# A change to a kernel

A Trainium2 kernel in raw Bass. Each change is traced through the code before it is run; then its result is given, and at the end why.

## The inputs

From the reference program:

~~~python
D_MODEL = 1024
BATCH = 1
SEQ = 256
DEPTH = 1
ATTN_HEADS = 8
ATTN_KV_HEADS = 2
ATTN_GROUP = ATTN_HEADS // ATTN_KV_HEADS
ATTN_HEAD_DIM = 64
ATTN_WIDTH = ATTN_HEADS * ATTN_HEAD_DIM
KV_WIDTH = ATTN_KV_HEADS * ATTN_HEAD_DIM
WINDOW = 128
ATTN_BLOCK = 128
HGRN_HEADS = 4
HGRN_DK = 128
HGRN_DV = 128
HGRN_WIDTH = HGRN_HEADS * HGRN_DK
HGRN_V_WIDTH = HGRN_HEADS * HGRN_DV
HGRN_CHUNK = 32
N_BRANCHES = 2
IN_WIDTH = ATTN_WIDTH + 2 * KV_WIDTH + 2 * HGRN_WIDTH + 2 * HGRN_V_WIDTH + N_BRANCHES * D_MODEL
PEER_HEADS = 8
PEER_N_KEYS = 128
PEER_N_EXPERTS = PEER_N_KEYS * PEER_N_KEYS
PEER_KEY_DIM = 128
PEER_TOPK = 16
PEER_TOKEN_BLOCK = 128
EPS = 1e-6
MASK_VALUE = -1e30
N_MEM = 256
D_MIX = D_MODEL
D_A = D_MIX // 4
D_B = D_MIX // 4
D_C = D_MIX // 2
H_A = 4
H_B = 4
H_C = 4
DH_A = D_A // H_A
DH_B = D_B // H_B
DH_C = D_C // H_C
CHUNK = 128
CONV_B = 31
CONV_C = 4
CONV_F = 3
N_XHEADS = 4
DH_X = D_MODEL // N_XHEADS
D_FF = ((8 * D_MODEL // 3 + 255) // 256) * 256
def setup_inputs(seed=0):
    out = dict(first_inputs(seed))
    for name, value in second_inputs(seed + 1).items():
        if name != "x":
            out[name + "_2"] = value
    return out
def setup_inputs(seed=0):
    import zlib
    import numpy as np
    out = dict(_drawn_inputs(seed))
    spreads = {}
    factors = {'hgrn_lb_logits': 3.351,
     'norm_mix_g_2': 2.989,
     'b_igate_2': 64.0,
     'ln_a_g_2': 8.0,
     'ln_a_b_2': 8.0,
     'conv_b_b_2': 4.061,
     'gn_b_g_2': 8.0,
     'gn_b_b_2': 8.0,
     'conv_c_b_2': 3.574,
     'hn_c_g_2': 7.824,
     'skip_c_2': 8.0,
     'norm_x_g_2': 8.0,
     'norm_mem_g_2': 8.0,
     'norm_ffn_g_2': 11.962,
     'conv_f_b_2': 17.227,
     'final_g_2': 7.844}
    for name, (base, spread) in spreads.items():
        noise = np.random.default_rng([zlib.crc32(name.encode()), seed]).standard_normal(out[name].shape)
        drawn = base * np.exp(spread * noise) if base else spread * noise
        out[name] = __import__('jax').numpy.asarray(drawn.astype(out[name].dtype))
    for name, factor in factors.items():
        out[name] = (out[name] * factor).astype(out[name].dtype)
    return out
~~~

## The kernel

This version passes the check below. Parts that the changes do not touch are left out, as marked.

~~~python
from contextlib import ExitStack
import numpy as np
import concourse.bass as bass
from concourse import mybir
ALU = mybir.AluOpType
ACT = mybir.ActivationFunctionType
F32 = mybir.dt.float32
F32R = mybir.dt.float32r
BF16 = mybir.dt.bfloat16
F16 = mybir.dt.float16
U32 = mybir.dt.uint32
I32 = mybir.dt.int32
AX = mybir.AxisListType.X
P = 128
D = 1024
T = 256
TB = 2
KD = D // P
# ... lines 19 to 28 left out
STREAMS = [
    ("w_in_t", 18),
# ... lines 31 to 35 left out
    ("w_pq", 16),
# ... lines 37 to 48 left out
    ("w_up", 44),
# ... lines 50 to 73 left out
BASE, NU = {}, 0
for _name, _k in STREAMS:
    BASE[_name] = NU
    NU += _k
def pair_table():
    stages = [
        ("w_in_t", 0, 18, 2, "ev_act"), ("w_in_g", 0, 16, 2, "ev_act"), ("w_ap", 0, 4, 1, "ev_dve"),
        ("w_hp", 0, 4, 1, "ev_dve"), ("w_pq", 0, 16, 2, "ev_act"), ("u", 0, 128, 2, "ev_act"),
        ("w_xk", 0, 6, 2, "ev_act"), ("w2_t", 0, 8, 2, "ev_act"), ("w2_o", 0, 4, 2, "ev_act"),
        ("w2_v", 0, 2, 2, "ev_act"), ("w2_u", 0, 2, 2, "ev_act"), ("w_xk2", 0, 2, 2, "ev_act"),
        ("w_xq", 0, 8, 2, "ev_act"), ("w_up", 0, 44, 2, "ev_dve"),
    ]
    last, freed, first, n = [], [], {}, {"ev_act": 0, "ev_dve": 0}
    for name, a, b, size, by in stages:
        first[name] = len(last)
# ... lines 89 to 92 left out
    return last, freed, first
PAIR_LAST, PAIR_FREED, PAIR = pair_table()
def on_pool(i):
# ... lines 96 to 98 left out
    if slot == BASE["w_xk"] or i in (1, BASE["w_pq"] + 1, BASE["w_up"] + 1):
        return True
    return BASE["w2_t"] + 6 <= slot < BASE["w2_t"] + 14
def low_table():
    out, n = [], {"lo_dve": 0, "lo_pool": 0}
    for i in range(NU):
        by = "lo_pool" if on_pool(i) else "lo_dve"
        n[by] += 1
        out.append((by, n[by]))
    return out
LOW = low_table()
UNITS = [(name, i) for name, k in STREAMS for i in range(k)]
ACC0 = {name: i + 1 for i, name in enumerate(("w_in_hi", "w_out", "v", "w2_out", "w_xo", "w_down"))}
ACC1 = {name: i + 1 for i, name in enumerate(("w_out", "v", "w2_out", "w_xo", "w_down"))}
B_TAPS = (2, 0, 3, 0, 6, 7, 7, 6)
U1_STEPS = (1,) * 13 + (2,)
SEMS = """
hi lo_dve lo_pool w acc0 acc1 ev_act ev_dve
n_sq n_sum n_rstd n_scaled n_tr n_hi n_lo r_add final half
lb_dve lb_act at_bias at_pe at_act at_dve hi_ev hg_pe hg_act hg_dve mg_sum mg_hi mg_lo
sc_pe sc_act rt_pe rt_act rt_dve g_og g_pe g_mul ca_hi ca_lo
# ... lines 120 to 126 stand in the diff
        self.sem, self.n = sem, 0
    def __call__(self, ins):
        self.n += 1
        return ins.then_inc(self.sem, 1)
class Side:
    def __init__(self):
        self.lists, self.marks = [[], [], [], []], set()
    def step(self, n=1):
        for _ in range(n):
            for z in self.lists:
                went = False
                while z and not went:
                    try:
                        next(z[0])
                        went = True
                    except StopIteration:
                        z.pop(0)
    def drain(self):
        while any(self.lists):
            self.step()
# ... lines 147 to 149 left out
def build(nc, x, mem, wdram, keep_d, con0_d, con1_d, con2_d, keys_d, w2c_d, gf_d, gf2_d, out):
    ctx = ExitStack()
    with ctx:
        def sb(name, n, dt=F32, c=ctx):
            return c.enter_context(nc.sbuf_tensor(name, [P, n], dt))
        def sem(name):
            return ctx.enter_context(nc.semaphore(name))
        banks = [ctx.enter_context(nc.psum_tensor(f"bank{i}", [P, 512], F32)) for i in range(8)]
        raw = [sb(f"raw{i}", UNIT) for i in range(NRAW)]
        whi = [sb(f"whi{i}", UNIT, F32R) for i in range(NSPL)]
        wlo = [sb(f"wlo{i}", UNIT, F32R) for i in range(NSPL)]
        keep = sb("keep", NKEEP)
        xres = sb("xres", 2048)
        hTh = sb("hTh", 2048, F32R)
        hTl = sb("hTl", 2048, F32R)
        small = sb("small", 256)
        with ExitStack() as c:
            iT = sb("iT", 3 * T, c=c)
        with ExitStack() as c:
            wgp = (sb("wgh", 8 * 36, F32R, c), sb("wgl", 8 * 36, F32R, c))
        oh1 = sb("oh1", OB * P, F16)
        og_eq = sb("og_eq", OB * 64, F16)
        og = sb("og", 2 * OB * 64, F16)
        gate2 = sb("gate2", 2 * T, F16)
# ... lines 174 to 179 stand in the diff
            R1 = (sb("R1h", 4096, F32R, c), sb("R1l", 4096, F32R, c))
        with ExitStack() as c:
            A2 = sb("A2", 32768, c=c)
        with ExitStack() as c:
            R3 = (sb("R3h", 4096, F32R, c), sb("R3l", 4096, F32R, c))
            A3 = sb("A3", 24576, c=c)
        A4 = sb("A4", 8192)
        R4 = (sb("R4h", 5632, F32R), sb("R4l", 5632, F32R))
        s = {n: sem(f"s_{n}") for n in SEMS}
        s_raw = [sem(f"s_raw{i}") for i in range(NRAW)]
        s_in, s_in2, s_keep, s_con0, s_con1, s_con2, s_keys, s_w2c, s_gf, s_gf2, s_mem, s_out = (
            sem(n) for n in ("s_in", "s_in2", "s_keep", "s_con0", "s_con1", "s_con2", "s_keys", "s_w2c", "s_gf", "s_gf2",
                             "s_mem", "s_out"))
        def pick(tile, at, table):
            def f(name, a=0, b=None):
                o, n = table[name]
                return tile[:, at + o + a:at + o + (n if b is None else b)]
            return f
        def t3(ap, a):
            return ap.rearrange("p (a b) -> p a b", a=a)
# ... lines 200 to 215 left out
        hTv = (t3(hTh[:, :], KD), t3(hTl[:, :], KD))
# ... lines 217 to 223 left out
        scr = a1(5632, 2048)
# ... lines 225 to 250 left out
        eb = scr[:, 1024:2048]
        yo = scr[:, 0:1024]
# ... lines 253 to 294 left out
        scr3 = a3(4096, 2048)
# ... lines 296 to 334 left out
        xs = A4[:, 2048:4096]
# ... lines 336 to 341 left out
        def W(i):
            return whi[i % NSPL][:, :], wlo[i % NSPL][:, :]
        def pe_program(e):
            free = [None] * 8
            side = Side()
            pair = [0]
            def use(b):
                if free[b]:
                    e.wait_ge(*free[b])
                free[b] = None
            def mm(o, l, r, st=True, sp_=True):
                return e.matmul(o, l, r, start=st, stop=sp_, skip_group_check=True)
            def three(o, a, b, start, stop):
                mm(o, a[0], b[0], start, False)
                mm(o, a[0], b[1], False, False)
                return mm(o, a[1], b[0], False, stop)
            def tr(o, i):
                k = i.shape[0]
                return e.transpose(o, i, ident[0:k, 0:k])
            def unit(i):
# ... lines 362 to 369 stand in the diff
                        e.wait_ge(s["n_scaled"], 8 * j + 4 * b + k2 + 1)
                        for kk in range(2):
                            ins = tr(banks[bks[k2]][:, (kk * 2 + b) * P:(kk * 2 + b + 1) * P],
                                     src[:, b * D + (2 * k2 + kk) * P:b * D + (2 * k2 + kk + 1) * P])
# ... lines 374 to 381 stand in the diff
                    i = u0 + u
                    wv = [z.rearrange("p (n k c) -> p n k c", n=per, k=K) for z in unit(i)]
                    for j in range(per):
                        n = u * per + j
                        q = pair[0]
                        bk = 4 + q % 3
                        if n % 2 == 0:
                            use(bk)
                        for k in range(K):
                            if n == 0 and first:
                                first(k)
                            ins = three(banks[bk][:, (n % 2) * 256:(n % 2 + 1) * 256], [z[:, j, k, :] for z in wv],
                                        [z[:, k, :] for z in src], k == 0, k == K - 1)
                        if n % 2:
                            by, n_ev = PAIR_FREED[q]
                            free[bk] = (s[by], n_ev)
                            pair[0] += 1
                    ins.then_inc(s["w"], 1)
                    if after:
                        after(u)
                    side.step(steps[(i + 1) % len(steps)])
            def lin_A(u0, src, K, N, bks, ready, pair=True):
                per, nh = UNIT // N, N // 512
                def block(u, b, wv, half=None):
                    for kk in range(per):
                        k = u * per + kk
                        for h in range(nh) if half is None else (half,):
                            if k == 0:
                                use(bks[b * nh + h])
                            ins = three(banks[bks[b * nh + h]][:, :], [z[:, k, b * P:(b + 1) * P] for z in src],
# ... lines 412 to 437 left out
            def attention(blk):
# ... lines 439 to 441 left out
                for h2 in range(4):
                    use(h2)
                    pb = t3(banks[h2][:, :], 2)
                    for q in range(2):
                        h = 2 * h2 + q
                        kv, j = h // 4, h % 4
                        ins = mm(pb[:, q, 0:nk], aqT[64 * kv:64 * kv + 64, j, blk * P:(blk + 1) * P],
# ... lines 449 to 451 left out
                for _ in range(5):
                    yield
                for kv in range(2):
                    for a in range(blk + 1):
                        g = kv * (blk + 1) + a
                        e.wait_ge(s["at_dve"], d0 + 6)
                        use(g)
# ... lines 459 to 465 left out
                use(bo)
                po = banks[bo]
                for kv in range(2):
                    for j in range(4):
                        for a in range(blk + 1):
                            ins = mm(po[64 * kv:64 * kv + 64, j * P:(j + 1) * P],
# ... lines 472 to 475 left out
            def hgrn():
# ... lines 477 to 482 left out
                for b in range(TB):
                    use(b)
# ... lines 485 to 488 left out
                for b in range(TB):
                    use(2 + b)
                    for h in range(4):
                        ins = mm(banks[2 + b][:, h * P:(h + 1) * P], h_kinv[:, h * T + b * P:h * T + (b + 1) * P],
# ... lines 493 to 498 left out
                for n in range(7):
                    b, r = n // 4, 32 * (n % 4)
                    use(n % 4)
                    for h in range(4):
                        ins = mm(banks[n % 4][:, h * P:(h + 1) * P], kdT[r:r + 32, b, h, :], hiv[r:r + 32, b, h, :])
# ... lines 504 to 507 left out
                for h in range(4):
                    bk = (3, 0, 1, 2)[h]
                    use(bk)
                    pb = banks[bk]
                    for b in range(TB):
                        mm(pb[:, b * P:(b + 1) * P], hiv[:, b, h, :], AT[:, b, h, :], b == 0, False)
                    for n in range(1, 8):
                        ins = mm(pb[:, n * 32:(n + 1) * 32], hSv[:, h, n, :],
                                 q_s[:, h * T + n * 32:h * T + n * 32 + 32], False, n == 7)
                    ins.then_inc(s["hg_pe"], 1)
                    free[bk] = (s["hg_dve"], 20 + h)
# ... lines 519 to 521 left out
                for h2 in range(2):
                    bk = (3, 0)[h2]
                    use(bk)
                    mm(banks[bk][:, :], C1("mean128"), h_sq[:, h2 * 512:(h2 + 1) * 512]).then_inc(s["hg_pe"], 1)
                    free[bk] = (s["hg_dve"], 24 + h2)
                yield
                yield
            def routing(b):
                for _ in range(29):
                    yield
                e.wait_ge(s["rt_dve"], 4 * b + 2)
                use(b)
# ... lines 534 to 538 left out
            def gates(half):
                o1 = t4(oh1[:, :], OP, P)
                o2 = og[:, :].rearrange("p (m j i r) -> p m j i r", m=OP, j=2, r=2)
                for g in range(T // OB):
                    G = 32 * half + g
                    bk = gate_bank(half, g)
                    yield
                    e.wait_ge(s["g_og"], G + 1)
                    use(bk)
                    for q in range(OB):
                        for j in range(2):
                            ins = mm(banks[bk][:, q * 64:(q + 1) * 64], o1[:, q // 2, :, q % 2], o2[:, q // 2, j, :, q % 2],
                                     j == 0, j == 1)
                    ins.then_inc(s["g_pe"], 1)
                    free[bk] = (s["g_mul"], G + 1)
                    yield
            def mem_norm():
                for _ in range(4 + 2 + 2):
                    yield
                norm_pe(2, mscr, (4, 5, 6, 7))
                yield
                for _ in range(4):
                    yield
            def bridge():
                yield
# ... lines 564 to 570 stand in the diff
                use(0)
                for k in range(KD):
                    ins = three(banks[0][0:36, 0:256], [z[:, 36 * k:36 * k + 36] for z in wgp],
                                [z[:, k, :] for z in hTv], k == 0, k == KD - 1)
                ins.then_inc(s["gr_pe"], 1)
                free[0] = (s["gr_dve"], 1)
                for _ in range(7):
                    yield
                e.wait_ge(s["gr_dve"], 5)
                e.wait_ge(s["gr_act"], 4)
                use(1)
                for c in range(2):
                    tr(banks[1][:, c * 4:c * 4 + 4], Rr[:, c * P:(c + 1) * P])
                    tr(banks[1][:, 8 + c * 4:12 + c * 4], emm[:, c * P:(c + 1) * P])
                tr(banks[1][:, 16:20], t0[:, P:T]).then_inc(s["gr_pe"], 1)
                free[1] = (s["gr_dve"], 6)
                yield
            def mixer_a():
                yield
                yield
                e.wait_ge(s["ma_dve"], 4)
                e.wait_ge(s["wsT"], 4)
                use(7)
                for h in range(4):
                    for b in range(TB):
                        o = (h // 2) * 256 + b * P
                        ins = mm(banks[7][64 * (h % 2):64 * (h % 2) + 64, o:o + P],
# ... lines 598 to 603 left out
            def mixer_b():
                yield
                for _ in B_TAPS:
# ... lines 607 to 609 left out
                use(7)
                mm(banks[7][:, :], C2("mean64"), conv_o).then_inc(s["mb_pe"], 1)
# ... lines 612 to 614 left out
                use(7)
                mm(banks[7][:, :], C2("mean64"), conv_p).then_inc(s["mb_pe"], 1)
                free[7] = (s["mb_dve"], 4)
                for _ in range(5):
# ... lines 619 to 621 left out
            def mixer_c():
                for _ in range(6):
# ... lines 624 to 626 left out
                for q in range(2):
                    for j in range(2):
                        use(2 * q + j)
                        for i in range(2):
                            ins = mm(banks[2 * q + j][:, i * 256:(i + 1) * 256], wc[:, q, 2 * j + i, :],
# ... lines 632 to 635 left out
                for b in range(TB):
                    use(b)
                    for h in range(4):
                        ins = mm(banks[b][:, h * P:(h + 1) * P], xcT[:, h, b * P:(b + 1) * P], wc[:, 2, h, :])
                    ins.then_inc(s["mc_pe"], 1)
                    free[b] = (s["mc_act"], 9 + b)
                use(2)
                for h in range(4):
                    ins = mm(banks[2][:, h * P:(h + 1) * P], xcv[:, h, 0:P], wc[:, 1, h, :])
# ... lines 645 to 647 left out
                for j in range(2):
                    e.wait_ge(s["mc_act"], 8)
                    use(j)
                    for h in (2 * j, 2 * j + 1):
                        for c in range(2):
                            o = (h % 2) * 256 + c * P
                            ins = mm(banks[j][:, o:o + P], kTm[:, h, c * P:(c + 1) * P], qTm[:, h, c * P:(c + 1) * P])
# ... lines 655 to 657 left out
                for j in range(2):
                    use(2 + j)
                    mm(banks[2 + j][:, :], identb, maskb, True, False)
                    for h in (2 * j, 2 * j + 1):
                        ins = mm(banks[2 + j][:, (h % 2) * 256:(h % 2) * 256 + 256], C2("sel", h * P, (h + 1) * P)[0:4, :],
# ... lines 663 to 667 left out
                for j in range(2):
                    e.wait_ge(s["hd_act"], 6 + 2 * j)
                    use(2 + j)
                    for h in (2 * j, 2 * j + 1):
                        ins = mm(banks[2 + j][:, (h % 2) * 129:(h % 2) * 129 + 129], ksc[:, h, :], vn1[:, 0, h, :])
# ... lines 673 to 675 left out
                for h in range(4):
                    e.wait_ge(s["hd_dve"], h // 2 + 1)
                    e.wait_ge(s["hd_act"], 9 + h // 2)
                    use(h)
                    for c in range(2):
                        mm(banks[h][:, 129 * c:129 * c + 129], Em[:, h, c, :], vn1[:, c, h, :])
                    mm(banks[h][:, 258:387], qTm[:, h, P:T], cn[:, h, :]).then_inc(s["hd_pe"], 1)
                    free[h] = (s["hd_act"], 15 + h)
                for _ in range(4):
                    yield
                for j in range(2):
                    e.wait_ge(s["hd_act"], 16 + 2 * j)
                    e.wait_ge(s["hd_dve"], 10 + 2 * j)
                    use(2 + j)
# ... lines 690 to 699 left out
            def cross():
                for h2 in range(2):
                    while pair[0] - PAIR["w_xq"] < 2 * (h2 + 1):
                        yield
                    for b in range(TB):
                        e.wait_ge(s["ev_act"], PAIR_FREED[PAIR["w_xq"] + 2 * h2 + 1][1])
                        use(b)
                        pb = t3(banks[b][:, :], 2)
                        for q in range(2):
                            for k in range(2):
                                ins = mm(pb[:, q, :], qT2[:, 2 * (2 * h2 + q) + k, b * P:(b + 1) * P],
# ... lines 711 to 714 left out
                    for b in range(TB):
                        e.wait_ge(s["cr_dve"], 6 * h2 + 2 * b + 2)
                        use(2 + b)
                        for a in range(2):
                            for q in range(2):
                                ins = tr(banks[2 + b][:, (2 * a + q) * P:(2 * a + q + 1) * P],
                                         p2[:, 2 * h2 + b, q, a * P:(a + 1) * P])
                        ins.then_inc(s["cr_pe"], 1)
                        free[2 + b] = (s["cr_act"], 6 * h2 + 3 + b)
                    yield
                    for i in range(2):
                        h = 2 * h2 + i
                        e.wait_ge(s["cr_act"], 6 * h2 + 4)
                        use(i)
                        for j in range(2):
                            for a in range(2):
                                ins = mm(banks[i][:, j * 256:(j + 1) * 256],
                                         v2[:, a * D + (2 * h + j) * P:a * D + (2 * h + j + 1) * P],
                                         pT2[:, a, h, :], a == 0, a == 1)
                        ins.then_inc(s["cr_pe"], 1)
# ... lines 735 to 743 stand in the diff
            wv = [t3(z, KD) for z in unit(i)]
            for k in range(KD):
                ins = three(banks[6][:, 0:256], [z[:, k, :] for z in wv], [z[:, k, :] for z in hTv], k == 0, k == KD - 1)
            ins.then_inc(s["w"], 1)
            wv = [t3(z, KD) for z in unit(i + 1)]
            for b in range(TB):
                for k in range(KD):
                    ins = three(banks[6][:, 256 + b * P:256 + (b + 1) * P], [z[:, k, b * P:(b + 1) * P] for z in hTv],
                                [z[:, k, :] for z in wv], k == 0, k == KD - 1)
            ins.then_inc(s["w"], 1)
            free[6] = (s["ev_act"], 3)
            pair[0] += 1
            side.lists[0] += [attention(0), attention(1)]
            lin_T(BASE["w_in_t"] + 6, 12, hTv, KD)
            lin_A(BASE["w_in_hi"], hTv, KD, 512, (4, 5), lambda k: None)
            free[4], free[5] = (s["hi_ev"], 1), (s["hi_ev"], 2)
            side.drain()
            side.lists[0].append(hgrn())
            side.step()
            lin_T(BASE["w_in_g"], 16, hTv, KD)
            e.wait_ge(s["at_dve"], 14)
            lin_T(BASE["w_ap"], 4, yaT, 4)
            side.drain()
            e.wait_ge(s["hg_dve"], 27)
            lin_T(BASE["w_hp"], 4, yhT, 4)
# ... lines 769 to 776 stand in the diff
                for g in range(4):
                    use(g)
                    for q in range(4):
                        ins = mm(banks[g][:, q * P:(q + 1) * P], qT[:, 4 * g + q, b * P:(b + 1) * P],
                                 keys[:, (4 * g + q) * P:(4 * g + q + 1) * P])
                    ins.then_inc(s["sc_pe"], 1)
                    free[g] = (s["sc_act"], 4 * b + g + 1)
            side.lists[0] += [routing(0), routing(1)]
            lin_T(BASE["u"], 62, hTv, KD, steps=U1_STEPS)
            side.drain()
            side.lists[0] += [gates(0), gates(1)]
            lin_T(BASE["u"] + 62, 66, hTv, KD)
            for i in range(4):
                use(i)
            for n in range(128):
                if n == 62:
                    side.drain()
                if n == 126:
                    continue
                both = [n] if n < 126 else [126, 127]
                wv = [unit(BASE["v"] + m) for m in both]
# ... lines 798 to 823 left out
            lin_T(BASE["w_xk"], 6, mT, KD, lambda k: e.wait_ge(s["n_lo"], 24) if k == 0 else None)
            e.wait_ge(s_con2, 16)
            side.drain()
            lin_T(BASE["w2_t"], 2, hTv, KD, normed(3))
            side.lists[2].append(gate_rows())
            lin_T(BASE["w2_t"] + 2, 2, hTv, KD)
            side.lists[0].append(mixer_b())
            side.lists[1].append(mixer_c())
            lin_T(BASE["w2_t"] + 4, 8, hTv, KD)
            bv = 4 + pair[0] % 3
            use(bv)
            for i in range(2):
                wv = [t3(z, 4) for z in unit(BASE["w2_v"] + i)]
                for b in range(TB):
                    for k in range(4):
                        ins = three(banks[bv][:, b * 256:(b + 1) * 256], [z[:, 4 * i + k, b * P:(b + 1) * P] for z in hTv],
# ... lines 840 to 848 left out
            lin_T(BASE["w2_u"], 2, hTv, KD)
            for i in range(2):
                bks = ((4, 5), (6, 7))[i]
                lin_A(BASE["w_xv"] + 4 * i, mT, KD, 512, bks, lambda k: None, False)
                for b in range(TB):
                    free[bks[b]] = (s["xv_ev"], 2 * i + b + 1)
            def mixed(k):
                j = k // 2
                side.until(("y_a", "y_b", "y_c0", "y_c1")[j])
                e.wait_ge(s[("ma_dve", "mb_dve", "hd_dve", "hd_dve")[j]], (8, 6, 15, 16)[j])
            lin_A(BASE["w2_out"], yT, KD, D, (4, 5, 6, 7), mixed)
            for i in range(4):
                free[4 + i] = (s["r_add"], 8 + i + 1)
            side.drain()
            def norm_x():
                norm_pe(4, xs2)
                yield
            side.lists[0].append(norm_x())
            lin_T(BASE["w_xk2"], 2, mT, KD)
            side.drain()
            side.lists[0].append(cross())
            lin_T(BASE["w_xq"], 8, hTv, KD, normed(4))
            def head_ready(k):
                h = k // 2
                side.until(f"o{h}")
                e.wait_ge(s["cr_dve"], 6 * (h // 2) + 5 + h % 2)
# ... lines 875 to 882 stand in the diff
            pair = [0]
            own = Own(s["own_act"])
            def act(o, i, func, **kw):
                return e.activation(o, i, func, **kw)
            def hi(i):
                if i >= NU:
                    return
                e.wait_ge(s_raw[i % NRAW], 16 * (i // NRAW + 1))
                if i >= NSPL:
                    e.wait_ge(s["w"], i - NSPL + 1)
                act(W(i)[0], raw[i % NRAW][:, :], ACT.Copy).then_inc(s["hi"], 1)
            def squares(src, scratch, b, h):
                o = b * D + h * 512
                act(scratch[:, o:o + 512], src[:, o:o + 512], ACT.Square, scale=float(D ** -0.5),
                    accum_out=small[:, 4 * b + h:4 * b + h + 1]).then_inc(s["n_sq"], 1)
            def residual_squares(r, scratch, blocks=range(TB)):
                for b in blocks:
                    for h in range(2):
                        e.wait_ge(s["r_add"], 4 * r + 2 * b + h + 1)
                        squares(xres, scratch, b, h)
            def norm_hi(j, gname, dst, k2, bks=(0, 1, 2, 3)):
                e.wait_ge(s["n_tr"], 8 * j + 4 + k2 + 1)
                for kk in range(2):
                    k = 2 * k2 + kk
                    act(dst[0][:, k, :], banks[bks[k2]][:, kk * 256:(kk + 1) * 256], ACT.Copy,
                        scale=K_(gname, k, k + 1)).then_inc(s["n_hi"], 1)
            def lin_T(u0, units, evict, after=None, per=1, steps=(1,)):
                for u in range(units):
                    i = u0 + u
                    hi(i + 2)
                    if (u + 1) * per % 2 == 0:
                        q = pair[0]
                        e.wait_ge(s["w"], i + 1)
                        evict((u + 1) * per - 2, t3(banks[4 + q % 3][:, :], 2))
                        pair[0] += 1
                    if after:
                        after(u)
                    side.step(steps[(i + 1) % len(steps)])
# ... lines 921 to 954 left out
            def hgrn():
                e.wait_ge(s["hg_dve"], 4)
                act(scr[:, 0:1024], f_s, ACT.Ln).then_inc(s["hg_act"], 1)
# ... lines 958 to 962 left out
                act(decay.unsqueeze(2), bl, ACT.Exp).then_inc(s["hg_act"], 1)
# ... lines 964 to 987 left out
            def routing(b):
                for _ in range(21):
# ... lines 990 to 993 left out
                for _ in range(8):
# ... lines 995 to 1002 left out
            def mem_norm():
# ... lines 1004 to 1009 left out
                for _ in range(4):
# ... lines 1011 to 1015 left out
            def bridge():
                for b in range(TB):
                    residual_squares(1, scr3, (b,))
                    yield
                for b in range(TB):
                    for h in range(2):
                        e.wait_ge(s["final"], 2 * b + h + 1)
                        squares(xres, scr3, b, h)
                    yield
                yield
                for k2 in range(4):
                    norm_hi(3, "g_mix2", hTv, k2)
# ... lines 1028 to 1042 left out
            def mixer_a():
                for _ in range(4):
# ... lines 1045 to 1049 left out
            def mixer_b():
                yield
                for _ in B_TAPS:
# ... lines 1053 to 1074 left out
            def mixer_c():
                for _ in range(3):
# ... lines 1077 to 1126 left out
                for _ in range(3):
# ... lines 1128 to 1160 left out
            for b, landed in enumerate([s_in, s_in2]):
                e.wait_ge(landed, 16)
                for h in range(2):
                    squares(xres, scr, b, h)
            e.wait_ge(s_keep, 16)
            hi(0)
            norm_hi(0, "g_mix", hTv, 0)
            hi(1)
            for k2 in range(1, 4):
                norm_hi(0, "g_mix", hTv, k2)
            e.wait_ge(s["lb_dve"], 1)
            act(lbs[:, 12:20], lbs[:, 4:12], ACT.Exp).then_inc(s["lb_act"], 1)
            lin_T(BASE["w_in_t"], 4, copy_to(aqT))
            hi(BASE["w_in_t"] + 6)
            hi(BASE["w_in_t"] + 7)
            e.wait_ge(s["w"], BASE["w_in_t"] + 6)
# ... lines 1177 to 1183 left out
            lin_T(BASE["w_in_t"] + 6, 12, take_in)
# ... lines 1185 to 1204 left out
            residual_squares(0, scr)
            hi(BASE["w_pq"] + 1)
            for k2 in range(4):
                norm_hi(1, "g_ffn", hTv, k2)
            lin_T(BASE["w_pq"], 16, copy_to(qT))
# ... lines 1210 to 1276 left out
            def norm_x():
                for k2 in range(4):
                    norm_hi(4, "g_x2", hTv, k2)
# ... lines 1280 to 1286 left out
            residual_squares(3, xs)
            hi(BASE["w_up"] + 1)
            for k2 in range(4):
                norm_hi(5, "g_ffn2", hTv, k2)
# ... lines 1291 to 1307 left out
            lin_T(BASE["w_up"], 44, ffn_copy, ffn_rest)
# ... lines 1309 to 1311 left out
            residual_squares(4, xs)
        def dve_program(e):
            side = Side()
            pair = [0]
            own = Own(s["own_dve"])
# ... lines 1317 to 1335 left out
            def scaled(r, src, dst, b, part=range(4)):
                e.wait_ge(s["n_rstd"], 2 * r + b + 1)
                for c in part:
                    o = b * D + c * 256
                    ts(dst[:, o:o + 256], src[:, o:o + 256], small[:, 4 * b + 2:4 * b + 3], None, ALU.mult
                       ).then_inc(s["n_scaled"], 1)
            def norm_scale(r, src, dst, b):
                rms_sum(r, b)
                scaled(r, src, dst, b)
            def norm_lo(j, gname, dst, k2, bks=(0, 1, 2, 3)):
                e.wait_ge(s["n_hi"], 8 * j + 2 * k2 + 2)
                for kk in range(2):
                    k = 2 * k2 + kk
                    stt(dst[1][:, k, :], banks[bks[k2]][:, kk * 256:(kk + 1) * 256], K_(gname, k, k + 1),
                        dst[0][:, k, :].bitcast(F32), ALU.mult, ALU.subtract).then_inc(s["n_lo"], 1)
# ... lines 1351 to 1371 left out
            def lin_T(u0, units, evict=None, before=None, per=1, steps=(1,)):
                for u in range(units):
                    i = u0 + u
                    lo(i + 2)
                    if before:
                        before(u)
                    if (u + 1) * per % 2 == 0:
                        q = pair[0]
                        if evict:
                            e.wait_ge(s["w"], i + 1)
                            evict((u + 1) * per - 2, t3(banks[4 + q % 3][:, :], 2))
                        pair[0] += 1
                    side.step(steps[(i + 1) % len(steps)])
# ... lines 1385 to 1392 left out
            def conv(dst, src, w, taps):
                own(ts(dst, src, w(taps - 1), None, ALU.mult))
                for j in range(taps - 1):
                    z = taps - 1 - j
                    again()
                    ins = stt(dst[:, z:T], src[:, 0:T - z], w(j), dst[:, z:T], ALU.mult, ALU.add)
# ... lines 1399 to 1401 left out
            def attention(blk):
# ... lines 1403 to 1426 left out
                tt(Ev, Ev, rc.unsqueeze(2).to_broadcast([P, 8, nk]), ALU.mult).then_inc(s["at_dve"], 1)
# ... lines 1428 to 1435 left out
            def hgrn():
# ... lines 1437 to 1443 left out
                e.tensor_tensor_scan(h_b, C1("reset"), scr[:, 0:1024], 0.0, ALU.mult, ALU.add).then_inc(s["hg_dve"], 1)
# ... lines 1445 to 1447 left out
                tt(h_kd.rearrange("p (n c) -> p n c", c=32), bl.to_broadcast([P, 32, 32]),
# ... lines 1449 to 1462 left out
                for b in range(TB):
                    e.wait_ge(s["hg_pe"], 3 + b)
                    e.copy_predicated(AT[:, b], C1("hmask").bitcast(I32).unsqueeze(1).to_broadcast([P, 4, P]),
# ... lines 1466 to 1499 left out
            def top16(src, work, vals, idxs, n, per):
                again()
                for j in range(n):
                    ins = e.max(vals[:, j, 0:8], src[:, j, :])
# ... lines 1504 to 1508 left out
                for j in range(n):
                    ins = e.match_replace(work[:, j, :], vals[:, j, 0:8], src[:, j, :], -3e38)
# ... lines 1511 to 1522 left out
                for j in range(n):
                    e.max_index(idxs[:, j, 0:8], vals[:, j, 0:8], src[:, j, :])
# ... lines 1525 to 1529 left out
            def routing(b):
# ... lines 1531 to 1542 left out
                own(tt(t4(cand, 8, 16), vv[:, :, 0, :].unsqueeze(3).to_broadcast(shape),
                       v2p.unsqueeze(2).to_broadcast(shape), ALU.add))
# ... lines 1545 to 1554 left out
                tt(t3(bex, 8), bv, bv[:, :, 0:1].to_broadcast([P, 8, 16]), ALU.subtract).then_inc(s["rt_dve"], 1)
                yield
                for q in range(2):
# ... lines 1558 to 1560 left out
                    for g in range(4):
                        own(tt(t4(banks[g][:, :], 2, 16), ps[:, 2 * g:2 * g + 2, :].unsqueeze(3).to_broadcast(part),
                               banks[7][:, 0:16].unsqueeze(1).unsqueeze(1).to_broadcast(part), ALU.is_equal))
                    again()
                    for g in range(4):
                        own(tt(t4(oh2[:, g * 512:(g + 1) * 512], 2, 16), t4(banks[g][:, :], 2, 16),
                               iv[:, 2 * g:2 * g + 2, q, :].unsqueeze(2).to_broadcast(part), ALU.mult))
# ... lines 1568 to 1576 left out
                tt(t3(bex, 8), t3(bex, 8), scw[:, 392:400].unsqueeze(2).to_broadcast([P, 8, 16]), ALU.mult
                   ).then_inc(s["rt_dve"], 1)
                for _ in range(3):
# ... lines 1580 to 1594 left out
            def gates(half):
# ... lines 1596 to 1600 left out
                def build(g):
# ... lines 1602 to 1606 left out
                    tt(o1, io.unsqueeze(1).to_broadcast(shape), rows.unsqueeze(2).to_broadcast(shape), ALU.is_equal)
# ... lines 1608 to 1610 left out
                    own(tt(eq, io[:, lo64:lo64 + 64, :].unsqueeze(1).to_broadcast(shape),
                           cols_.unsqueeze(2).to_broadcast(shape), ALU.is_equal))
                    shape = [P, OP, 2, 64, 2]
                    again()
                    tt(o2, eq.unsqueeze(2).to_broadcast(shape),
                       gv[:, t // 2:t // 2 + OP, :, :].unsqueeze(3).to_broadcast(shape), ALU.mult).then_inc(s["g_og"], 1)
# ... lines 1617 to 1635 left out
            def mem_norm():
                for _ in range(4):
# ... lines 1638 to 1648 left out
            def bridge():
# ... lines 1650 to 1657 left out
                scaled(4, xres, scr3, 0)
                rms_sum(4, 1)
                yield
                scaled(4, xres, scr3, 1)
                yield
                yield
                for k2 in range(4):
                    norm_lo(3, "g_mix2", hTv, k2)
# ... lines 1666 to 1743 left out
            def mixer_b():
# ... lines 1745 to 1777 left out
                for _ in range(4):
# ... lines 1779 to 1788 left out
            def mixer_c():
# ... lines 1790 to 1812 left out
                for _ in range(6):
# ... lines 1814 to 1830 left out
                own(e.tensor_copy(dn[:, 4:8].unsqueeze(2), comb[:, :, P:P + 1]))
# ... lines 1832 to 1876 left out
            def cross():
                for h2 in range(2):
                    while pair[0] - PAIR["w_xq"] < 2 * (h2 + 1):
                        yield
                    for b in range(TB):
# ... lines 1882 to 1890 left out
                        tt(p2[:, g, :, :], p2[:, g, :, :], rc.unsqueeze(2).to_broadcast([P, 2, 256]), ALU.mult
# ... lines 1892 to 1903 left out
            scaled(0, xres, scr, 0, (0, 1))
            e.wait_ge(s_in2, 16)
            rms_sum(0, 1)
            scaled(0, xres, scr, 0, (2, 3))
            scaled(0, xres, scr, 1)
            lo(0)
            e.wait_ge(s_keep, 16)
            for k2 in range(4):
                norm_lo(0, "g_mix", hTv, k2)
# ... lines 1913 to 1927 left out
            lin_T(BASE["w_in_t"], 4)
            lo(BASE["w_in_t"] + 6)
            lo(BASE["w_in_t"] + 7)
            pair[0] += 1
            side.lists[0] += [attention(0), attention(1)]
            lin_T(BASE["w_in_t"] + 6, 12)
            lin_A(BASE["w_in_hi"], 4, 2)
            side.drain()
            side.lists[0].append(hgrn())
            side.step()
            lin_T(BASE["w_in_g"], 16)
            def merge_a(n, pb):
                e.wait_ge(s["ev_act"], PAIR_FREED[PAIR["w_in_g"] + 7][1])
                tt(ga[:, n:n + 2, :], ga[:, n:n + 2, :], pb, ALU.mult).then_inc(s["ev_dve"], 1)
            def merge_h(n, pb):
                tt(gh[:, n:n + 2, :], gh[:, n:n + 2, :], pb, ALU.mult).then_inc(s["ev_dve"], 1)
                e.wait_ge(s["ev_dve"], 4 + n // 2 + 1)
                tt(ga[:, n:n + 2, :], ga[:, n:n + 2, :], gh[:, n:n + 2, :], ALU.add).then_inc(s["mg_sum"], 1)
                e.wait_ge(s["mg_hi"], n // 2 + 1)
                tt(mrg[1][:, n:n + 2, :], ga[:, n:n + 2, :], mrg[0][:, n:n + 2, :].bitcast(F32), ALU.subtract
                   ).then_inc(s["mg_lo"], 1)
            lin_T(BASE["w_ap"], 4, merge_a, per=2)
            side.drain()
            lin_T(BASE["w_hp"], 4, merge_h, per=2)
            lin_A(BASE["w_out"], 8, hold=True)
# ... lines 1953 to 1961 stand in the diff
            side.lists[0] += [gates(0), gates(1)]
            lin_T(BASE["u"] + 62, 66)
            cut_acts(0)
            cut_acts(1)
            for n in range(128):
                lo(BASE["v"] + n + 2)
                if n == 62:
                    side.drain()
                cut_acts(n + 2)
                if n == 126:
                    continue
                side.step()
                if n == 72:
                    side.lists[0].append(mem_norm())
            side.lists[0].append(bridge())
            side.step()
            lin_T(BASE["w_xk"], 6)
            e.wait_ge(s_con2, 16)
            side.drain()
            e.wait_ge(s["wg_hi"], 1)
            tt(wgp[1][:, :], C2("wgate"), wgp[0][:, :].bitcast(F32), ALU.subtract).then_inc(s["wg_lo"], 1)
            e.tensor_copy(identb, ident).then_inc(s["mask"], 1)
            ts(t3(maskb, 4), C2("causal").unsqueeze(1).to_broadcast([P, 4, P]), NEG, -NEG, ALU.mult, ALU.add
# ... lines 1985 to 2004 left out
            def norm_x():
                for k2 in range(4):
                    norm_lo(4, "g_x2", hTv, k2)
# ... lines 2008 to 2014 left out
            residual_norm("w_xo", 4, BASE["w_xo"] + 8, 6, xs)
            for k2 in range(4):
                norm_lo(5, "g_ffn2", hTv, k2)
# ... lines 2018 to 2025 left out
            def ffn_rest(u):
# ... lines 2027 to 2032 left out
                elif u % 2 and 3 <= u < 47:
# ... lines 2034 to 2036 left out
                    q = PAIR["w_up"] + j
                    tt(cF[:, z:z + T], gF[:, z:z + T], t3(banks[4 + q % 3][:, :], 2)[:, 1, :], ALU.mult
                       ).then_inc(s["ev_dve"], 1)
            lin_T(BASE["w_up"], 44, ffn_conv, ffn_rest)
# ... lines 2041 to 2048 left out
        def pool_program(e):
            side = Side()
            own = Own(s["own_pool"])
# ... lines 2052 to 2057 left out
                for b in range(TB):
                    st = small[:, 4 * b:4 * b + 4]
                    e.wait_ge(s["n_sum"], 2 * r + b + 1)
                    e.tensor_tensor(st[:, 2:3], st[:, 3:4], mhalf, ALU.pow).then_inc(s["n_rstd"], 1)
            def units(u0, n, steps=(1,)):
                for i in range(u0, u0 + n):
                    lo(i + 2)
                    side.step(steps[(i + 1) % len(steps)])
            def mixer_c():
                e.wait_ge(s["hd_dve"], 7)
                e.tensor_tensor(hq, hq, mhalf.to_broadcast([P, 8]), ALU.pow).then_inc(s["hd_pool"], 1)
                yield
            def mixer_a():
                for b in range(TB):
                    o = stg[:, 16 * b:16 * b + 16]
                    e.wait_ge(s["ma_dve"], b + 1)
                    e.tensor_tensor(o[:, 9:10], o[:, 8:9], mhalf, ALU.pow).then_inc(s["ma_pool"], 1)
                yield
            def mem_norm():
                for _ in range(4):
# ... lines 2078 to 2083 stand in the diff
            e.wait_ge(s["n_scaled"], 8)
            lo(1)
            e.wait_ge(s_con0, 16)
            for h in range(8):
                slope = float(np.float32(2.0 ** (-(h + 1))))
                e.tensor_scalar(bias8[:, h * 256:(h + 1) * 256], C0("dist"), -slope, None, ALU.mult
                                ).then_inc(s["at_bias"], 1)
            e.wait_ge(s["at_bias"], 8)
            for h in range(8):
                e.tensor_tensor(bias8[:, h * 256:(h + 1) * 256], bias8[:, h * 256:(h + 1) * 256], C0("wmask"), ALU.add
                                ).then_inc(s["at_bias"], 1)
            rstd(1)
            e.wait_ge(s["n_scaled"], 16)
            lo(BASE["w_pq"] + 1)
            units(BASE["u"], 128)
            for n in range(128):
                lo(BASE["v"] + n + 2)
                if n == 126:
                    continue
                side.step()
# ... lines 2104 to 2122 left out
            lo(BASE["w_up"] + 1)
            units(BASE["w_up"], 66)
            rstd(7)
        def sp_program(e):
# ... lines 2127 to 2143 left out
            fetch_to(BASE["w_pq"] + 6)
            e.wait_ge(s["w"], BASE["w_pq"])
# ... lines 2146 to 2157 left out
            fetch_to(BASE["w_up"] + 6)
# ... lines 2159 to 2169 left out
        def _(e):
            sp_program(e)
        @block.tensor
        def _(e):
            pe_program(e)
        @block.vector
        def _(e):
            dve_program(e)
        @block.scalar
        def _(e):
            act_program(e)
        @block.gpsimd
        def _(e):
            pool_program(e)
def fill(table, n, values):
    c = np.zeros((P, n), np.float32)
# ... lines 2186 to 2189 left out
def shape_constants():
# ... lines 2191 to 2193 left out
    sel = np.zeros((4, 4, P), np.float32)
# ... lines 2195 to 2217 left out
def gate_columns(w):
    o = np.zeros((P, KD, 36), np.float32)
    for q in range(2):
        o[:, :, 32 * q:32 * q + 4] = w[:, 4 * q:4 * q + 4].reshape(KD, P, 4).transpose(1, 0, 2)
    return o.reshape(P, KD * 36)
def layout(a):
# ... lines 2224 to 2226 left out
    s["w_in_t"] = tiles_T(np.concatenate([w[:, heads], w[:, 512:1792], w[:, 2304:2816]], 1))
# ... lines 2228 to 2232 left out
    s["w_pq"] = tiles_T(a["w_peer_q"][0])
    u = a["peer_u"][0].reshape(P, P, KD, P)
# ... lines 2235 to 2248 left out
    s["w_up"] = np.ascontiguousarray(up.reshape(2, 22, P, UNIT).transpose(1, 0, 2, 3).reshape(44, P, UNIT))
# ... lines 2250 to 2268 left out
    for name, table, off, n in (("keep", KEEP, KOFF, NKEEP), ("con0", CON0, OFF0, NCON0), ("con1", CON1, OFF1, NCON1),
                                ("con2", CON2, OFF2, NCON2)):
        o[name] = fill(off, n, {k: v[k] for k, _ in table})
# ... lines 2272 to 2295 left out
~~~

## The check

Each version is built for the chip and then run in the instruction-level simulator with its race detector on. The run must end, and the outputs must be finite and agree with the reference within bounds. A version can fail by a data race, a semaphore race, a deadlock, NaN or inf, wrong values, a read of memory that it has not written, or a refusal by the build. The simulator fills memory that was never written with NaN and refuses most reads of bytes that still belong to an earlier tile.

## Change 1, to the kernel above

~~~diff
--- before.py
+++ after.py
@@ -120,7 +120,7 @@
 wsT wg_hi wg_lo gr_pe gr_act gr_dve ma_pe ma_act ma_dve ma_pool mb_pe mb_act mb_dve mc_pe mc_act mc_dve
 hd_pe hd_act hd_dve hd_pool mask xv_ev cr_pe cr_act cr_dve
 ff_a ff_c ff_g ff_h ff_lo
-own_act own_dve own_pool
+own_act own_dve own_pool zeros
 """.split()
 class Own:
     def __init__(self, sem):
@@ -174,6 +174,7 @@
         row_b = sb("row_b", T, F16)
         col_b = sb("col_b", T, F16)
         iota_b = sb("iota_b", P * 2, F16)
+        zero_b = sb("zero_b", P, BF16)
         first_cut = (sb("first_h", 2 * T, F32R), sb("first_l", 2 * T, F32R))
         with ExitStack() as c:
             A1 = sb("A1", 24576, c=c)
@@ -362,8 +363,14 @@
                 by, n = LOW[i]
                 e.wait_ge(s[by], n)
                 return W(i)
-            def norm_pe(j, src, bks=(0, 1, 2, 3)):
+            def spin(n, bk):
+                use(bk)
+                for _ in range(n):
+                    mm(banks[bk][:, :], zero_b[:, :], zero_b[:, :].unsqueeze(1).to_broadcast([P, 4, P]))
+            def norm_pe(j, src, bks=(0, 1, 2, 3), spins=(0, 0)):
                 for b in range(TB):
+                    if spins[b]:
+                        spin(spins[b], 7)
                     for k2 in range(4):
                         if b == 0:
                             use(bks[k2])
@@ -374,8 +381,13 @@
                         ins.then_inc(s["n_tr"], 1)
                 for k2 in range(4):
                     free[bks[k2]] = (s["n_lo"], 8 * j + 2 * k2 + 2)
-            def normed(j):
-                return lambda k: e.wait_ge(s["n_lo"], 8 * j + 2 * (k // 2) + 2) if k % 2 == 0 else None
+            def normed(j, spins=0):
+                def first(k):
+                    if k == 0 and spins:
+                        spin(spins, 7)
+                    if k % 2 == 0:
+                        e.wait_ge(s["n_lo"], 8 * j + 2 * (k // 2) + 2)
+                return first
             def lin_T(u0, units, src, K, first=None, after=None, steps=(1,)):
                 per = KD // K
                 for u in range(units):
@@ -564,7 +576,7 @@
                 yield
                 yield
                 yield
-                norm_pe(3, scr3)
+                norm_pe(3, scr3, spins=(0, 4))
                 yield
             def gate_rows():
                 e.wait_ge(s["wg_lo"], 1)
@@ -735,9 +747,11 @@
                         free[i] = (s["cr_dve"], 6 * h2 + 5 + i)
                         side.marks.add(f"o{h}")
                     yield
+            e.wait_ge(s["zeros"], 1)
+            spin(15, 7)
             e.wait_ge(s_keep, 16)
-            norm_pe(0, scr)
-            lin_T(BASE["w_in_t"], 4, hTv, KD, normed(0))
+            norm_pe(0, scr, spins=(0, 1))
+            lin_T(BASE["w_in_t"], 4, hTv, KD, normed(0, 2))
             e.wait_ge(s_con1, 16)
             i = BASE["w_in_t"] + 4
             use(6)
@@ -769,8 +783,8 @@
             lin_A(BASE["w_out"], mrg, KD, D, (0, 1, 2, 3), lambda k: e.wait_ge(s["mg_lo"], k // 2 + 1))
             for i in range(4):
                 free[i] = (s["r_add"], i + 1)
-            norm_pe(1, scr)
-            lin_T(BASE["w_pq"], 16, hTv, KD, normed(1))
+            norm_pe(1, scr, spins=(4, 2))
+            lin_T(BASE["w_pq"], 16, hTv, KD, normed(1, 4))
             e.wait_ge(s["ev_act"], PAIR_FREED[PAIR["w_pq"] + 7][1])
             e.wait_ge(s_keys, 16)
             for b in range(TB):
@@ -875,8 +889,8 @@
             lin_A(BASE["w_xo"], oT2, KD, D, (4, 5, 6, 7), head_ready)
             for i in range(4):
                 free[4 + i] = (s["r_add"], 12 + i + 1)
-            norm_pe(5, xs)
-            lin_T(BASE["w_up"], 44, hTv, KD, normed(5))
+            norm_pe(5, xs, spins=(4, 2))
+            lin_T(BASE["w_up"], 44, hTv, KD, normed(5, 4))
             lin_A(BASE["w_down"], aF, 22, D, (0, 1, 2, 3), lambda k: e.wait_ge(s["ff_lo"], k + 1))
         def act_program(e):
             side = Side()
@@ -1953,9 +1967,10 @@
             residual_norm("w_out", 0, BASE["w_out"] + 8, 1, scr)
             for k2 in range(4):
                 norm_lo(1, "g_ffn", hTv, k2)
+            lin_T(BASE["w_pq"], 16)
+            e.wait_ge(s["w"], BASE["w_pq"] + 1)
             own(e.tensor_copy(banks[7][:, 0:16], K_("iota16")))
             own(e.tensor_copy(t3(iota_b[:, :], P), K_("iota").unsqueeze(2).to_broadcast([P, P, 2])))
-            lin_T(BASE["w_pq"], 16)
             side.lists[0] += [routing(0), routing(1)]
             lin_T(BASE["u"], 62, steps=U1_STEPS)
             side.drain()
@@ -2078,6 +2093,7 @@
                     yield
                 rstd(2)
                 yield
+            e.memset(zero_b[:, :], 0.0).then_inc(s["zeros"], 1)
             own(e.memset(mhalf, -0.5))
             e.wait_ge(own.sem, own.n)
             rstd(0)
~~~

### Trace

1. Hunks in order.
 - SEMS gains `zeros`.
 - `zero_b` is a new [128,128] BF16 tensor, 256 bytes per partition, between `iota_b` and `first_cut`.
 - `spin(n, bk)` is added, and `norm_pe` gets `spins`.
 - `normed` gets `spins`, issued at k == 0.
 - `bridge` calls `norm_pe(3, scr3, spins=(0, 4))`.
 - The PE start waits `zeros` >= 1 and spins 15 times into bank 7; norm 0 gets (0, 1) and 2.
 - Norms 1 and 5 get (4, 2) and 4 each.
 - The DVE copies of `iota16` into bank 7 and of `iota` into `iota_b` move behind `lin_T(BASE["w_pq"], 16)` and a wait on `w`.
 - Pool gets the memset of `zero_b`.

2. Is `zero_b` written before its first read? Pool runs `e.memset(zero_b[:, :], 0.0).then_inc(s["zeros"], 1)` ahead of `own(e.memset(mhalf, -0.5))`. No wait is printed in front of it in the program body. PE runs `e.wait_ge(s["zeros"], 1)` before `spin(15, 7)`, and all other spins come later on PE. The increment sits on the memset itself, and one increment meets one wait. The bytes are never written again. That closes NaN and the `zeros` wait.

3. Could `zero_b` share bytes with something live? `iT` (3·256·4 = 3072 bytes) and `wgp` (2·288·4 = 2304 bytes) are allocated in stacks that close at once, so `oh1` and what follows reuse those bytes. `G = 32 * half + g` over `range(T // OB)` gives OB = 8. Then oh1 is 2048 bytes, og_eq 1024, og 2048, gate2 1024, and row_b, col_b and iota_b are 512 each. `zero_b` starts 7680 bytes past the common base, beyond 3072. A1, A2 and A3 start after `first_cut`, as A4 and R4 do. Nothing printed overlaps it.

4. Is there space? Each of A1+R1, A2 and A3+R3 comes to 131072 bytes, but NRAW, NSPL and NKEEP are in left-out lines, so the total cannot be formed. Growth is 256 bytes. A small refusal risk remains open.

5. Is the spin matmul legal? The stationary operand is `zero_b[:, :]`, 128x128 BF16. The moving one is `zero_b[:, :].unsqueeze(1).to_broadcast([P, 4, P])`, 4·128 = 512 elements per partition with a zero step in a free dimension; dim 0 still steps one row. The output is 512 FP32, one 2 KiB bank, which is the Trainium skill's limit in its PSUM page for one matmul. Both operands have one dtype and the output is FP32. Output is 2-D against a 3-D moving operand; the element counts agree. Whether the builder insists on equal rank is not stated by the printed code.

6. Does a spin disturb another accumulation group? Each uses `start=True, stop=True` on bank 7. By the Trainium skill's PSUM page the flag clears bits in that bank only. The transposes of norms 0, 1, 3 and 5 use banks 0-3 and the `lin_T` pairs use 4-6, so no open group in those loses its bits. In `normed`, spin comes before the first `three` of pair 0.

7. Bank 7 at the start: `free[7]` is None for `spin(15, 7)`, the one spin in norm 0 at b = 1, and the two before `w_in_t` unit 0. The printed initial ACT and DVE work touches SBUF and banks 0-3. Later PE writes follow in order; a reader of a later bank-7 product waits on a later PE matmul, and the TensorE page says matmuls complete in program order. No crossing access is seen here.

8. Bank 7 at norm 1: four spins, then two, then four at `w_pq` unit 0. An earlier PE user of bank 7 would record itself in `free`, though lines that may assign it are left out. The dangerous party is `own(e.tensor_copy(banks[7][:, 0:16], K_("iota16")))`. In its old place it followed norm_lo(1), which does not wait for the four `normed(1, 4)` spins, so they could overlap or overwrite it. In its new place it follows `e.wait_ge(s["w"], BASE["w_pq"] + 1)`.

9. Does that wait really cover the spins? PE increments `w` once per unit on the unit's last matmul, units in order. Value BASE+1 is unit 0 of `w_pq`. In that unit n == 0, k == 0 calls `first(0)`, which spins, then the matmuls run, then `ins.then_inc(s["w"], 1)`. All ten spins are issued earlier and so complete earlier. The next printed spin is in `bridge`. No later spin can clobber the iota before routing has used it.

10. Does the move break anything on DVE? `lin_T(BASE["w_pq"], 16)` there has no `evict`, so it does `lo(i + 2)`, moves `pair` and steps a side that was drained before `w_hp` and not refilled since. At u = 0 it makes lo(w_pq+2), at u = 15 lo(w_pq+17). None of these needs iota. PE evictions in `w_pq` go through ACT. The copies still precede `routing`, which calls `again()` before its reads, and `gates`, which reads `iota_b` later. PE does not wait on the moved copies before unit 0, so no cycle forms.

11. Could `use(7)` deadlock in `bridge`? `mem_norm` ends with `norm_pe(2, mscr, (4, 5, 6, 7))`, setting `free[7]` to n_lo 8·2+2·3+2 = 24. `w_xk` unit 0 already waits for `n_lo` 24 on k == 0 before its side step. DVE queues `mem_norm` at n == 72, ahead of `bridge` in the same list. The spins at b = 1 come after the b = 0 transposes, into a bank whose last reader has finished. The gates of both halves were drained at n == 62. `mixer_a` and `mixer_b` use bank 7 afterwards through `use(7)`.

12. Norm 5: `lin_A(w_xo)` sets `free[7]` to r_add 12+3+1 = 16, so the first spin waits for the last residual add. Does that add need the norm transposes? It comes from the residual step of `w_xo`, whose inputs are accumulator banks; the transposes are needed only by ACT norm_hi and DVE norm_lo, both later. Blocking PE on 16 closes no cycle. The two and four further spins find None and follow PE order. The FFN pairs stay in banks 4-6 and `w_down` in 0-3.

13. Weighing: the riskiest new access is the spins in bank 7 against the DVE iota; `e.wait_ge(s["w"], BASE["w_pq"] + 1)` closes it. All spins write zeros that no one reads. Residual doubts are the 2-D/3-D operand pairing, the unformable space total and the left-out `free[7]` assignments. A pass is the forecast, with a build refusal next.

Verdict before the run: it passes the check (chance of passing: 83 in 100).

### Result

The version passed the check. It also gave the right result on a Trainium2 chip.

## Why change 1 passed

A near version failed with a data race:

~~~text
PsumBankConflict: PSUM bank conflict (core 0): DVE WRITE(bank7) and the earlier PE WRITE(bank7) both use PSUM bank 7, partitions 0-31, and nothing orders them: the earlier instruction is PE instruction #1382 and engine DVE is only synchronized with PE instructions through #1378.
Prior Instruction I-2521 :  PE Matmult out=[dt.float32@bank7_set:[[512, 128], [1, 512]]] in=[dt.bfloat16@zero_b_set:[[128, 128], [0, 4], [1, 128]], dt.bfloat16@zero_b_set:[[128, 128], [1, 128]]] start_tensor_calc=True stop_tensor_calc=True tile_size=(128, 128) tile_position=(0, 0) 
[cut]
~~~

From that version to this one:

~~~diff
--- before.py
+++ after.py
@@ -1968,7 +1968,8 @@
             for k2 in range(4):
                 norm_lo(1, "g_ffn", hTv, k2)
+            lin_T(BASE["w_pq"], 16)
+            e.wait_ge(s["w"], BASE["w_pq"] + 1)
             own(e.tensor_copy(banks[7][:, 0:16], K_("iota16")))
             own(e.tensor_copy(t3(iota_b[:, :], P), K_("iota").unsqueeze(2).to_broadcast([P, P, 2])))
-            lin_T(BASE["w_pq"], 16)
             side.lists[0] += [routing(0), routing(1)]
             lin_T(BASE["u"], 62, steps=U1_STEPS)
~~~

The weak point is PSUM bank 7 around norm 1. PE now issues ten spins there: four and two through `norm_pe(1, scr, spins=(4, 2))`, then four through `normed(1, 4)` at k == 0 of `w_pq` unit 0. DVE writes its iota into the same bank with `own(e.tensor_copy(banks[7][:, 0:16], K_("iota16")))`.

In the near version that copy stood directly after the `norm_lo(1, ...)` loop, before `lin_T(BASE["w_pq"], 16)`. The norm chain orders DVE only behind the transposes. The message says DVE is synchronized with PE through #1378, while the conflicting PE Matmult, reading `zero_b`, is #1382. That gap of four likely is the four `normed(1, 4)` spins; the message does not name their call.

`e.wait_ge(s["w"], BASE["w_pq"] + 1)` closes it. Unit 0's last matmul does `ins.then_inc(s["w"], 1)` after all ten spins, and the Trainium skill's TensorE page says matmuls complete in program order. The next printed spin is in `bridge`, after routing and gates are drained.

The deciding rule is in the message and in the skill's PSUM page: two engines must not use one bank and quadrant unordered. In the kernel before the change no spins existed.

The trace in hindsight. The forecast was right. Steps 8 and 9 decided it: step 8 found the iota copy against the `normed(1, 4)` spins, and step 9 closed it with the wait on `w`. The near version's message confirms that hazard.

The byte counts (7680, 131072), the ten spins and the semaphore values 24 and 16 recount correctly.

The pass settles the doubts of steps 4 and 5: the space suffices, and the builder takes a 2-D output with a `[0, 4]` moving pattern, which the message also prints. Step 8's view of `free[7]` rests on left-out lines. So, in part, does step 10's claim that routing "calls `again()` before its reads": no printed `again()` stands directly before the read of `banks[7][:, 0:16]`.

To carry over. When filler matmuls are added to a spare PSUM bank, list every other engine's access to that bank and check that each is ordered against the fillers, for instance waited for before the first filler, or behind a wait (direct or through another engine) on the increment of the last filler or of a PE matmul or transpose issued after it, not merely of the real work before it.
